# A change to a kernel

A Trainium2 kernel in raw Bass. Each change is traced through the code before it is run; then its result is given, and at the end why.

## The inputs

From the reference program:

~~~python
D_MODEL = 1024
BATCH = 1
SEQ = 256
DEPTH = 2
N_HEADS_ATTN = 8
HEAD_DIM = 64
N_KV_GROUPS = 2
HEADS_PER_GROUP = N_HEADS_ATTN // N_KV_GROUPS
D_ATTN = N_HEADS_ATTN * HEAD_DIM
D_KV = N_KV_GROUPS * HEAD_DIM
D_CONV = D_MODEL - D_ATTN
CONV_WIDTH = 3
CMP_BLOCK = 32
CMP_STRIDE = 16
CMP_OVERLAP = CMP_BLOCK // CMP_STRIDE
CMP_HIDDEN = 256
SEL_BLOCK = 64
SEL_RATIO = SEL_BLOCK // CMP_STRIDE
N_SELECT = 16
WINDOW = 512
Q_BLOCK = 128
ROPE_THETA = 500000.0
ROPE_DIM = HEAD_DIM // 4
D_FF = 2816
N_GATES = 3 * N_HEADS_ATTN
D_IN_PROJ = D_ATTN + 6 * D_KV + N_GATES + 3 * D_CONV
EPS = 1e-6
NEG_INF = -1e30
FORCE_SCORE = 1e9
MAX_POS_OFFSET = 1024
SCALE = 1.0 / math.sqrt(HEAD_DIM)
DEPTH_2 = 1
GRID_W = 64
CTX_LEN = 256
N_MOD = 6
F_GROUPS = 8
F_GROUP_DIM = 128
F_WIDTH = F_GROUPS * F_GROUP_DIM
D_INNER = 2 * D_MODEL
N_HEADS = D_INNER // HEAD_DIM
N_GROUPS = 4
HEADS_PER_GROUP_2 = N_HEADS // N_GROUPS
D_STATE = 128
BC_WIDTH = N_GROUPS * D_STATE
CONV_K = 5
CHUNK = 128
def setup_inputs(seed=0):
    out = dict(first_inputs(seed))
    for name, value in second_inputs(seed + 1).items():
        if name != "x":
            out[name + "_2"] = value
    return out
def setup_inputs(seed=0):
    import zlib
    import numpy as np
    out = dict(_drawn_inputs(seed))
    spreads = {}
    factors = {'cmp_pe_k': 8.0,
     'cmp_pe_v': 3.398,
     'ctx_2': 8.0,
     'c_ctx_2': 6.061,
     'b_mod_2': 3.707,
     'norm1_w_2': 7.136,
     'norm2_w_2': 3.548,
     'conv_b_2': 8.0,
     'd_skip_2': 64.0,
     'ssd_norm_w_2': 8.0,
     'b_router_2': 8.0,
     'b_gate_up_2': 8.0,
     'b_down_2': 42.027}
    for name, (base, spread) in spreads.items():
        noise = np.random.default_rng([zlib.crc32(name.encode()), seed]).standard_normal(out[name].shape)
        drawn = base * np.exp(spread * noise) if base else spread * noise
        out[name] = __import__('jax').numpy.asarray(drawn.astype(out[name].dtype))
    for name, factor in factors.items():
        out[name] = (out[name] * factor).astype(out[name].dtype)
    return out
~~~

## The kernel

This version passes the check below. Parts that the changes do not touch are left out, as marked.

~~~python
import numpy as np
import concourse.bass as bass
from concourse import mybir
F32 = mybir.dt.float32
F32R = mybir.dt.float32r
I32 = mybir.dt.int32
U32 = mybir.dt.uint32
ALU = mybir.AluOpType
ACT = mybir.ActivationFunctionType
AX = mybir.AxisListType
P = 128
SEQ = 256
# ... lines 13 to 47 left out
SHARED = {name: sem for sem, names in {
# ... lines 49 to 51 left out
    "second_dve": "mod_T tap cx_lo acs_lo acs_wide dt xw_c xw h1 h_decayed decay yo y_sum y z_mul AB_even uT_lo y_lo hx_lo g0 gated mix mix_lo o_gained",
    "second_act": "conv_silu tap_first cx_hi acs_hi turn_out softplus d_exp h0 cbT dec_exp z_out z_silu gate AB_odd uT_hi y_hi hx_hi g_out mix_hi masks",
# ... lines 54 to 76 left out
    def at(self, name, *key, back=0):
        sem, n = self.sem(name), self.known.get((name, key), 1)
        return sem, self.value(name, n, back)
# ... lines 80 to 115 left out
def constants():
# ... lines 117 to 119 left out
    c["ident"] = np.eye(P)
# ... lines 121 to 130 left out
def constants_2():
# ... lines 132 to 139 left out
    c["before"] = (i[:, None] < i[None, :]).astype(np.float32)
# ... lines 141 to 153 left out
    at, off = {}, 0
    for k, v in c.items():
        at[k] = (off, v.shape[1])
        off += v.shape[1]
    return at, np.concatenate([v.astype(np.float32) for v in c.values()], axis=1)
# ... lines 159 to 175 left out
        self.h, self.k, self.width, self.chunk, self.j, self.buf, self.after = h, k, width, chunk, j, buf, after
class Chunk:
    def __init__(self, c, src, kt, width, slot, before):
        self.c, self.src, self.kt, self.width, self.slot, self.before, self.halves = c, src, kt, width, slot, before, []
        self.j0 = 0
class Kernel:
    def __init__(self, nc, t, known):
# ... lines 183 to 191 left out
        self.bank = [nc.alloc_psum_tensor(f"bank{i}", [P, 512], F32) for i in range(8)]
# ... lines 193 to 199 left out
        self.work, self.work_r = self.both("work", WORK)
# ... lines 201 to 204 left out
        self.ident = self.const("ident")
# ... lines 206 to 210 left out
        at = self.nc.sbuf_base
# ... lines 212 to 217 left out
    def plan_stream(self):
# ... lines 219 to 235 left out
        last_2 = self.in_slot[2].before if len(self.in_slot[2].halves) == 1 else self.in_slot[2]
# ... lines 237 to 266 left out
    def add_chunk(self, src, kt, width, split, by_column=False):
# ... lines 268 to 281 left out
    def sp_stream(self):
        sp, up = self.nc.sync, self.s.up
        for ch in self.chunks:
            for j in range(0 if ch.halves else -(-ch.kt * ch.width // HALF)):
                if ch.before:
                    sp.wait_ge(*self.free_at(ch.before, ch.j0 + j))
                cols = slice(j * HALF, min((j + 1) * HALF, ch.kt * ch.width))
                to = slice(ch.j0 * HALF + cols.start, ch.j0 * HALF + cols.stop)
                sp.dma_start(self.ring[ch.slot][:, to], ch.src[:, cols]).then_inc(
                    *up(f"dma_ring{ch.slot}_{ch.j0 + j}", ch.c))
            for half in ch.halves:
                if ch.before:
                    sp.wait_ge(*self.free_at(ch.before, half.j))
# ... lines 295 to 307 left out
        act, at, up = self.nc.scalar, self.s.at, self.s.up
# ... lines 309 to 319 left out
        dve, at, up = self.nc.vector, self.s.at, self.s.up
# ... lines 321 to 329 left out
        pool, at, up = self.nc.gpsimd, self.s.at, self.s.up
# ... lines 331 to 335 left out
    def pe_take(self, wait=True):
# ... lines 337 to 354 left out
    def pe_wide(self, actT, banks, freed, turned=None):
        pe, at, up = self.nc.tensor, self.s.at, self.s.up
        k0 = 0
        while k0 < KD:
            half, w = self.pe_take()
            for m in range(MT):
# ... lines 361 to 364 left out
                for k in range(half.k):
                    mm = self.matmul3(self.bank[banks[m]][:, 0:half.width], actT,
                                      (slice(None), k0 + k, slice(m * P, (m + 1) * P)), w, (slice(None), k),
# ... lines 368 to 371 left out
    def pe_first(self, st, banks):
        pe, at, up = self.nc.tensor, self.s.at, self.s.up
        parts = [self.pe_take(wait=False) for j in range(2)]
        first, second = self.tiles_in
        for m in self.tiles_in:
            for j, (half, w) in enumerate(parts):
                out = self.bank[banks[m]][:, 0:half.width]
                tokens = slice(m * P, (m + 1) * P)
# ... lines 380 to 395 left out
        pe, at, up = self.nc.tensor, self.s.at, self.s.up
# ... lines 397 to 411 left out
    def pe_deep_part(self, actT, k_at, k_first, m, h, w, k, k_last=None):
        self.mm = self.matmul3(self.bank[2 * m + h][:, :], actT, (slice(None), k_at, slice(m * P, (m + 1) * P)),
                               w, (slice(None), k, slice(h * 512, (h + 1) * 512)), k_at == k_first, k_at == k_last)
    def pe_last(self, actT, k0, st, part_ready, inside=None):
        pe, at, up = self.nc.tensor, self.s.at, self.s.up
# ... lines 417 to 441 left out
        act, at, up = self.nc.scalar, self.s.at, self.s.up
# ... lines 443 to 448 left out
        pool, at, up = self.nc.gpsimd, self.s.at, self.s.up
# ... lines 450 to 455 left out
        pool, at, up = self.nc.gpsimd, self.s.at, self.s.up
# ... lines 457 to 462 left out
        act, at, up = self.nc.scalar, self.s.at, self.s.up
# ... lines 464 to 467 left out
        dve, at, up = self.nc.vector, self.s.at, self.s.up
# ... lines 469 to 471 left out
    def pe_turn(self, st, src, kt, waits):
        pe, at, up = self.nc.tensor, self.s.at, self.s.up
        for w in waits:
            pe.wait_ge(*at(*w))
        for q in range(kt // 2):
# ... lines 477 to 479 left out
            for k in (0, 1):
                for m in range(MT):
                    tr = pe.transpose(self.bank[b][:, k * SEQ + m * P:k * SEQ + (m + 1) * P],
                                      src[:, m, (2 * q + k) * P:(2 * q + k + 1) * P], self.ident)
            tr.then_inc(*up("turned", st, q))
    def act_turn_hi(self, st, gain, dst, kt):
        act, at, up = self.nc.scalar, self.s.at, self.s.up
# ... lines 487 to 498 left out
        dve, at, up = self.nc.vector, self.s.at, self.s.up
# ... lines 500 to 512 left out
    def pe_turn_x(self, st, m, h):
        pe, at, up = self.nc.tensor, self.s.at, self.s.up
        pe.wait_ge(*(at("x_new", self.turn_after[st], m, h) if self.turn_after[st] else at("dma_first", 0)))
        for k in range(4):
            tr = pe.transpose(self.bank[4 + 2 * m + h][:, k * P:(k + 1) * P],
                              self.x[:, m, (4 * h + k) * P:(4 * h + k + 1) * P], self.ident)
        tr.then_inc(*up("turned", st, m, h))
    def act_turn_x(self, st, gain, m, h):
        act, at, up = self.nc.scalar, self.s.at, self.s.up
# ... lines 522 to 526 left out
    def dve_turn_x(self, st, gain, m, h):
        dve, at, up = self.nc.vector, self.s.at, self.s.up
        dve.wait_ge(*at("turn_hi", st, m, h))
        for k in range(4):
            to = (slice(None), 4 * h + k, slice(m * P, (m + 1) * P))
# ... lines 532 to 536 left out
        act, at, up = self.nc.scalar, self.s.at, self.s.up
# ... lines 538 to 551 left out
        pool, at, up = self.nc.gpsimd, self.s.at, self.s.up
# ... lines 553 to 558 left out
    def dve_joint(self, st):
        dve, at, up = self.nc.vector, self.s.at, self.s.up
        dve.wait_ge(*at("dma_row", st))
        for m in self.tiles:
            for h in range(2):
                cols = slice(h * 512, (h + 1) * 512)
# ... lines 565 to 568 left out
            for h in range(2):
                cols = slice(h * 512, (h + 1) * 512)
# ... lines 571 to 592 left out
        at = self.layer * N_LAYER_COLS + LAYER_COLS[name][0]
        return self.cols[:, at:at + 8]
    def pool_ffn(self, st, before, post_row):
        if before:
            self.nc.gpsimd.wait_ge(*self.s.at("x_new", before, self.tiles_in[1], 1))
# ... lines 598 to 602 left out
    def pe_ffn(self, st):
        pe, at, up = self.nc.tensor, self.s.at, self.s.up
        if not self.before:
# ... lines 606 to 608 left out
        def hidden_turned(i, width):
            pe.wait_ge(*at("hid", st, i, MT - 1))
            for j2 in range(0, width // P, 2):
# ... lines 612 to 615 left out
                for j in (0, 1):
                    for m in range(MT):
                        tr = pe.transpose(self.bank[b][:, j * SEQ + m * P:j * SEQ + (m + 1) * P],
                                          self.hid[i % 2][:, m, (j2 + j) * P:(j2 + j + 1) * P], self.ident)
                tr.then_inc(*up("hid_turned", st, q))
        for i in range(N_GU):
            if i == 0 and self.before:
# ... lines 623 to 640 left out
    def act_ffn(self, st):
        act, at, up = self.nc.scalar, self.s.at, self.s.up
        if not self.before:
# ... lines 644 to 659 left out
        for i in range(N_GU + 1):
# ... lines 661 to 674 left out
            if i == 1 and not self.before:
# ... lines 676 to 678 left out
                act.copy(self.causal_r[:, 0:P], self.ident)
# ... lines 680 to 695 left out
    def dve_ffn(self, st):
        dve, at, up = self.nc.vector, self.s.at, self.s.up
        if not self.before:
# ... lines 699 to 707 left out
        if not self.before:
# ... lines 709 to 749 left out
    def ffn(self, st, before, pre, post_row, following):
        self.ffn_views()
        self.st, self.last_ffn = st, following is None
        self.before, self.gain, self.next = before, self.gain_of(pre), following
        self.tiles_in, self.tiles = (1, 0) if before and before[0] == "m" else (0, 1), (0, 1)
        self.gate_done, self.up_done = [None] * (N_GU + 1), [None] * (N_GU + 1)
        self.pool_ffn(st, before, post_row)
# ... lines 757 to 760 left out
        act, at, up = self.nc.scalar, self.s.at, self.s.up
# ... lines 762 to 768 left out
        for which in range(2):
# ... lines 770 to 773 left out
        dve, at, up, last = self.nc.vector, self.s.at, self.s.up, self.s.last
# ... lines 775 to 788 left out
        for which, quarter in ((0, 0.25), (1, 0.0)):
# ... lines 790 to 806 left out
        dve, up, last = self.nc.vector, self.s.up, self.s.last
# ... lines 808 to 816 left out
    def mixer_views(self):
        at = [0]
# ... lines 819 to 841 left out
        at[0] = scratch
# ... lines 843 to 850 left out
        self.units = [(b, m, g) for m in (1, 0) for b in range(2) for g in range(G)]
    def pool_mixer(self, st, before, post_row, conv_row):
        pool, at, up = self.nc.gpsimd, self.s.at, self.s.up
        pool.wait_ge(*at("x_new", before, 1, 1))
# ... lines 855 to 872 left out
    def head_rows(self, h):
        return slice(64 * (h % 2), 64 * (h % 2) + 64)
    def pe_turned(self, srcs, b, name, *key):
        for i, src in enumerate(srcs):
            for m in range(MT):
                tr = self.nc.tensor.transpose(self.bank[b][:, i * SEQ + m * P:i * SEQ + (m + 1) * P], src(m), self.ident)
        tr.then_inc(*self.s.up(name, *key))
    def pe_scores(self, st, i):
        pe, at, up, bank = self.nc.tensor, self.s.at, self.s.up, self.bank
        b, m, g = self.units[i]
# ... lines 883 to 897 left out
    def pe_turn_p(self, st, i):
        pe, at, up, bank = self.nc.tensor, self.s.at, self.s.up, self.bank
        b, m, g = self.units[i]
        pe.wait_ge(*at("p", st, i))
        for half in range(2):
# ... lines 903 to 906 left out
            for hh in (2 * half, 2 * half + 1):
                for kb in range(m + 1):
                    tr = pe.transpose(bank[4 + half][:, ((hh % 2) * 2 + kb) * P:((hh % 2) * 2 + kb + 1) * P],
                                      self.sc[i % 2][:, hh, kb * P:(kb + 1) * P], self.ident)
            tr.then_inc(*up("p_turned", st, i, half))
    def pe_values(self, st, i):
        pe, at, up = self.nc.tensor, self.s.at, self.s.up
        b, m, g = self.units[i]
# ... lines 915 to 924 left out
    def pe_mixer(self, st):
        pe, at, up, bank, ident = self.nc.tensor, self.s.at, self.s.up, self.bank, self.ident
# ... lines 927 to 980 left out
    def pe_bg(self, st, m):
        pe, at, up = self.nc.tensor, self.s.at, self.s.up
# ... lines 983 to 985 left out
        for j, (half, w) in enumerate(self.bg_parts):
            for k in range(half.k):
                mm = self.matmul3(self.bank[7][:, :], self.xT, (slice(None), 4 * j + k, slice(m * P, (m + 1) * P)), w,
                                  (slice(None), k), j == 0 and k == 0, j == 1 and k == 3)
# ... lines 990 to 994 left out
    def pe_turn_part(self, st, src, b):
        pe, up = self.nc.tensor, self.s.up
        for q in range(2):
            for k in (0, 1):
                for m in range(MT):
                    tr = pe.transpose(self.bank[b + q][:, k * SEQ + m * P:k * SEQ + (m + 1) * P],
                                      src[:, m, (2 * q + k) * P:(2 * q + k + 1) * P], self.ident)
            tr.then_inc(*up("turned", st, q))
    def pe_turn_u(self, st):
        pe, at = self.nc.tensor, self.s.at
# ... lines 1005 to 1008 left out
    def pe_turn_o(self, st, m):
        pe, at, up = self.nc.tensor, self.s.at, self.s.up
# ... lines 1011 to 1014 left out
        for k in range(4):
            tr = pe.transpose(self.bank[6 + k // 2][:, k % 2 * SEQ + m * P:k % 2 * SEQ + (m + 1) * P],
                              self.o[:, m, k * P:(k + 1) * P], self.ident)
        tr.then_inc(*up("turned", (st, "o"), m))
    def pe_out_u(self, st, j):
        pe, at, up = self.nc.tensor, self.s.at, self.s.up
# ... lines 1021 to 1032 left out
        pe, at, up, bank = self.nc.tensor, self.s.at, self.s.up, self.bank
# ... lines 1034 to 1044 left out
    def pe_compressed_turn(self, st):
        pe, at, up = self.nc.tensor, self.s.at, self.s.up
        pe.wait_ge(*at("cmp_hid", st))
        pe.wait_ge(*at("z", st, 5, 0))
        for hb in range(2):
            tr = pe.transpose(self.bank[7][:, hb * 64:(hb + 1) * 64], self.hid_c[0:64, hb * P:(hb + 1) * P],
                              self.ident[0:64, 0:64])
        tr.then_inc(*up("cmp_turned", st))
    def pe_compressed_kv(self, st):
        pe, at, up, bank = self.nc.tensor, self.s.at, self.s.up, self.bank
# ... lines 1055 to 1064 left out
        pe, at, up, bank = self.nc.tensor, self.s.at, self.s.up, self.bank
# ... lines 1066 to 1075 left out
    def pe_compressed_p(self, st):
        pe, at, up = self.nc.tensor, self.s.at, self.s.up
        pe.wait_ge(*at("mod_copied", self.mod_at + 2))
        pe.wait_ge(*at("cmp_p", st))
        for m in range(MT):
            tr = pe.transpose(self.bank[7][:, m * P:(m + 1) * P], self.s_c[:, m].rearrange("p a b n -> p (a b n)"),
                              self.ident)
        tr.then_inc(*up("cmp_p_turned", st))
    def pe_compressed_o(self, st, m):
        pe, at, up = self.nc.tensor, self.s.at, self.s.up
# ... lines 1086 to 1090 left out
        pe, at, up, bank = self.nc.tensor, self.s.at, self.s.up, self.bank
# ... lines 1092 to 1105 left out
        pe, at, up, bank = self.nc.tensor, self.s.at, self.s.up, self.bank
# ... lines 1107 to 1117 left out
        dve, at, up = self.nc.vector, self.s.at, self.s.up
# ... lines 1119 to 1124 left out
        dve, at, up = self.nc.vector, self.s.at, self.s.up
# ... lines 1126 to 1131 left out
    def act_exps(self, st, i):
        act, at, up = self.nc.scalar, self.s.at, self.s.up
        b, m, g = self.units[i]
# ... lines 1135 to 1146 left out
        act, up = self.nc.scalar, self.s.up
# ... lines 1148 to 1150 left out
        act, at = self.nc.scalar, self.s.at
# ... lines 1152 to 1157 left out
        act, at, up = self.nc.scalar, self.s.at, self.s.up
# ... lines 1159 to 1162 left out
    def act_mixer(self, st):
        act, at, up, bank = self.nc.scalar, self.s.at, self.s.up, self.bank
# ... lines 1165 to 1194 left out
        for i in range(8):
            b, m, g = self.units[i]
# ... lines 1197 to 1231 left out
        act, at, up = self.nc.scalar, self.s.at, self.s.up
# ... lines 1233 to 1237 left out
        act, at, up = self.nc.scalar, self.s.at, self.s.up
# ... lines 1239 to 1244 left out
    def dve_turn_o(self, st, m):
        dve, at, up = self.nc.vector, self.s.at, self.s.up
        dve.wait_ge(*at("turn_hi", (st, "o"), m))
        for k in range(4):
            to = (slice(None), k, slice(m * P, (m + 1) * P))
# ... lines 1250 to 1253 left out
        dve, at, up = self.nc.vector, self.s.at, self.s.up
# ... lines 1255 to 1258 left out
        act, at, up = self.nc.scalar, self.s.at, self.s.up
# ... lines 1260 to 1268 left out
        dve, at, up = self.nc.vector, self.s.at, self.s.up
# ... lines 1270 to 1277 left out
    def dve_max(self, st, i):
        dve, at, up = self.nc.vector, self.s.at, self.s.up
        b, m, g = self.units[i]
# ... lines 1281 to 1287 left out
    def dve_values(self, st, i):
        dve, at, up, last = self.nc.vector, self.s.at, self.s.up, self.s.last
        b, m, g = self.units[i]
# ... lines 1291 to 1307 left out
        dve, at, up = self.nc.vector, self.s.at, self.s.up
# ... lines 1309 to 1315 left out
    def dve_mixer(self, st):
        dve, at, up, last, bank = self.nc.vector, self.s.at, self.s.up, self.s.last, self.bank
# ... lines 1318 to 1359 left out
        for i in range(8):
            b, m, g = self.units[i]
# ... lines 1362 to 1408 left out
        dve, at, up = self.nc.vector, self.s.at, self.s.up
# ... lines 1410 to 1415 left out
        dve, at, up = self.nc.vector, self.s.at, self.s.up
# ... lines 1417 to 1421 left out
        dve, at, up, last, att = self.nc.vector, self.s.at, self.s.up, self.s.last, self.att
# ... lines 1423 to 1437 left out
        dve, at, up, last, att = self.nc.vector, self.s.at, self.s.up, self.s.last, self.att
# ... lines 1439 to 1454 left out
        pool, at, up, last = self.nc.gpsimd, self.s.at, self.s.up, self.s.last
# ... lines 1456 to 1466 left out
        dve, at, up = self.nc.vector, self.s.at, self.s.up
# ... lines 1468 to 1470 left out
    def mixer(self, st, before, post_row, conv_row, following):
        self.mixer_views()
        self.before, self.next = before, following
# ... lines 1474 to 1476 left out
        self.pool_mixer(st, before, post_row, conv_row)
# ... lines 1478 to 1480 left out
    def second_views(self):
# ... lines 1482 to 1490 left out
        at = -(-(1024 + n2 + N_COLS_2) // 32) * 32
# ... lines 1492 to 1497 left out
        self.acs_wide = [view(self.split[N_HI - 1], d * 1024, 8, P) for d in range(2)]
        self.g1, self.g2 = self.row, self.cols
        self.ctx = w(20480, MT, D)
        self.src = [w(14336, KD, SEQ), view(self.ring[2], 0, KD, SEQ)]
# ... lines 1502 to 1508 left out
        self.T = [{k: w(12032 + 128 * i, MT, 2, NH2) for i, k in enumerate(("dt", "dA", "acs", "dX"))},
                  {k: w(12736 + 128 * i, MT, 2, NH2)
                   for i, k in enumerate(("dt", "dA", "acs", "dX", "d_in", "d_all", "nb"))}]
# ... lines 1512 to 1541 left out
        self.units = [(d, m, g) for g in range(NG2) for d, m in ((0, 0), (1, 1), (0, 1), (1, 0))]
# ... lines 1543 to 1549 left out
        pool, up, t = self.nc.gpsimd, self.s.up, self.t
# ... lines 1551 to 1554 left out
    def act_context_norm(self):
        act, at, up = self.nc.scalar, self.s.at, self.s.up
# ... lines 1557 to 1560 left out
        for src, dst in ((self.ident, self.ident_r), (self.con["neg_f"], self.neg_r[0]), (self.con["neg_b"], self.neg_r[1]),
                         (self.con["group_of"], self.group_r)):
            i = act.copy(dst, src)
        i.then_inc(*up("masks", 0))
    def dve_gains(self):
        dve, at, up = self.nc.vector, self.s.at, self.s.up
# ... lines 1567 to 1573 left out
    def pe_turn_whole(self, st, src, waits):
        pe, at, up = self.nc.tensor, self.s.at, self.s.up
        for w in waits:
            pe.wait_ge(*at(*w))
        for q in range(KD // 2):
            for k in (0, 1):
                for m in range(MT):
                    tr = pe.transpose(self.bank[4 + q][:, k * SEQ + m * P:k * SEQ + (m + 1) * P],
                                      src[:, m, (2 * q + k) * P:(2 * q + k + 1) * P], self.ident)
            tr.then_inc(*up("turned", st, q))
    def act_turn_even(self, st, gain, shift, dst):
        act, at, up = self.nc.scalar, self.s.at, self.s.up
# ... lines 1586 to 1592 left out
        dve, at, up = self.nc.vector, self.s.at, self.s.up
# ... lines 1594 to 1609 left out
        act, at, up = self.nc.scalar, self.s.at, self.s.up
# ... lines 1611 to 1614 left out
        pe, at = self.nc.tensor, self.s.at
# ... lines 1616 to 1619 left out
        dve, at, up = self.nc.vector, self.s.at, self.s.up
# ... lines 1621 to 1627 left out
    def conv_turns(self, n):
        return self.blocks[n][0] != "C"
    def conv_at(self, n):
        return self.s.at("half_used", self.conv_half[n]) if n % 2 else self.s.at("conv_mm", n)
    def pe_conv(self, n):
        pe, at, up = self.nc.tensor, self.s.at, self.s.up
# ... lines 1634 to 1637 left out
        if n >= 5:
            pe.wait_ge(*at("tap", n - 3))
        elif n >= 3:
            pe.wait_ge(*at("hout", self.before, 0, n - 3))
        if n == 8:
            pe.wait_ge(*at("turn_even", "x1", 1))
        elif n in (0, 24):
            pe.wait_ge(*at("hx_lo" if n else "cx_lo", 0))
        x, cols = self.conv_src(n), slice(n % 2 * P, (n % 2 + 1) * P)
        for k in range(KD):
            for i, (y, z) in enumerate(((0, 0), (0, 1), (1, 0))):
                mm = pe.matmul(self.conv_bank(n)[:, 0:SEQ], w[y][:, k, cols], x[z][:, k, :], start=k == 0 and i == 0,
                               stop=k == KD - 1 and i == 2)
# ... lines 1651 to 1665 stand in the diff
        wt = self.conv_w[:, self.blocks[n][3]]
        act.wait_ge(*self.conv_at(n))
        if n >= 3:
            act.wait_ge(*at("conv_turned" if self.conv_turns(n - 3) else "conv_silu", n - 3))
        act.activation(self.acc[n % 3], self.conv_bank(n)[:, 0:SEQ], ACT.Identity, scale=wt[:, 2:3],
                       bias=wt[:, 5:6]).then_inc(*up("tap_first", n))
    def act_conv(self, n):
        act, at, up = self.nc.scalar, self.s.at, self.s.up
        kind, a, j, block = self.blocks[n]
        act.wait_ge(*at("tap", n))
        dst = {"B": self.BT, "C": self.CT}[kind][a][:, j, :] if kind in "BC" else self.acc[n % 3]
        act.activation(dst, self.acc[n % 3], ACT.Silu).then_inc(*up("conv_silu", n))
    def act_conv_turn(self, n):
        act, at, up = self.nc.scalar, self.s.at, self.s.up
# ... lines 1680 to 1686 stand in the diff
        if kind == "Xc" and a >= 2:
            act.wait_ge(*at("xw_c", a - 2))
        dst = {"Bc": lambda: self.Bc[a][:, :, cols], "Xc": lambda: self.Xc[a % 2][:, :, cols],
               "X": lambda: self.X[:, :, a * 512 + j * P:a * 512 + (j + 1) * P]}[kind]()
        act.copy(dst, src[:, 0:SEQ].rearrange("p (t n) -> p t n", t=MT)).then_inc(*up("turn_out", n))
    def dve_conv(self, n):
        dve, at, up, last = self.nc.vector, self.s.at, self.s.up, self.s.last
        kind, a, j, block = self.blocks[n]
        acc, src, wt = self.acc[n % 3], self.conv_bank(n), self.conv_w[:, block]
        dve.wait_ge(*at("tap_first", n))
        for tap in (0, 1, 3, 4):
            s = tap - 2
            to = acc[:, max(0, -s):SEQ - max(0, s)]
            if tap:
                dve.wait_ge(*last("tap"))
            dve.scalar_tensor_tensor(to, src[:, max(0, s):SEQ - max(0, -s)], wt[:, tap:tap + 1], to, ALU.mult,
                                     ALU.add).then_inc(*(up("tap", n) if tap == 4 else up("tap")))
# ... lines 1704 to 1714 left out
    def pe_cumsum(self, s):
        pe, at, up, bank = self.nc.tensor, self.s.at, self.s.up, self.bank
        dA = self.T[s]["dA"]
# ... lines 1718 to 1723 left out
    def pe_acs_turned(self):
        pe, at, up = self.nc.tensor, self.s.at, self.s.up
        dA = self.T[1]["dA"]
        pe.wait_ge(*at("dt", "ends", 1))
        for m in range(MT):
            for part in range(2):
                rows = slice(64 * m + 32 * part, 64 * m + 32 * part + 32)
# ... lines 1731 to 1734 left out
        act, at, up = self.nc.scalar, self.s.at, self.s.up
        act.wait_ge(*at("acs_turned", 0))
        act.copy(self.acs_T, self.bank[5][:, 0:2 * P].rearrange("p (d n) -> p d n", d=2)).then_inc(*up("acs_hi", 0))
    def dve_acs_lo(self):
        dve, at, up = self.nc.vector, self.s.at, self.s.up
        dve.wait_ge(*at("acs_hi", 0))
        for m in range(MT):
            rows = slice(64 * m + 32, 64 * m + 64)
            dve.tensor_tensor(self.acs_T[rows], self.bank[5][rows, 0:2 * P].rearrange("p (d n) -> p d n", d=2),
                              self.acs_T[rows].bitcast(F32), ALU.subtract).then_inc(*up("acs_lo", m))
    def dve_acs_wide(self, d):
        dve, at, up = self.nc.vector, self.s.at, self.s.up
# ... lines 1747 to 1749 left out
        dve.tensor_tensor(self.acs_wide[d], spread(self.acs_T[:, d].bitcast(F32), 1, 8),
                          self.con["head_of"].unsqueeze(2).broadcast_to([P, 8, P]), ALU.mult).then_inc(*up("acs_wide", d))
    def act_softplus(self, s):
        act, at, up, last = self.nc.scalar, self.s.at, self.s.up, self.s.last
        tmp = self.tmp2
        act.wait_ge(*at("dt", "raw", s))
        act.activation(tmp, flat(self.T[s]["dt"]), ACT.Abs).then_inc(*up("softplus"))
# ... lines 1757 to 1762 left out
    def act_dt(self, s):
        act, at, up = self.nc.scalar, self.s.at, self.s.up
        T = self.T[s]
        act.wait_ge(*at("dt", "ends", s))
        if s:
            act.activation(flat(T["nb"]), flat(T["nb"]), ACT.Ln).then_inc(*up("d_exp"))
            act.activation(flat(T["d_in"]), flat(T["acs"]), ACT.Exp).then_inc(*up("d_exp"))
            act.activation(flat(T["d_all"]), flat(T["d_all"]), ACT.Exp).then_inc(*up("d_exp"))
        act.activation(flat(T["dX"]), flat(T["dX"]), ACT.Exp).then_inc(*up("d_exp", s))
    def dve_dt_raw(self, s):
        dve, up = self.nc.vector, self.s.up
        dve.wait_ge(*self.raw_at(self.dt_chunk[s]))
        dve.tensor_tensor(self.T[s]["dt"].rearrange("p t d h -> p t (d h)"),
                          self.bank[5][:, 256:384].rearrange("p (t n) -> p t n", t=MT),
                          spread(self.col2["dt_bias"], 1, MT), ALU.add).then_inc(*up("dt", "raw", s))
    def dve_dt_step(self, s):
        dve, at, up, last = self.nc.vector, self.s.at, self.s.up, self.s.last
        T = self.T[s]
        dtf = flat(T["dt"])
# ... lines 1782 to 1786 left out
        dve.scalar_tensor_tensor(T["dA"].rearrange("p t d h -> p t (d h)"), T["dt"].rearrange("p t d h -> p t (d h)"),
                                 -1.0, spread(self.a_neg, 1, MT), ALU.mult, ALU.mult).then_inc(*up("dt", "dA", s))
    def dve_dt_ends(self, s):
        dve, at, up, last = self.nc.vector, self.s.at, self.s.up, self.s.last
        T, total = self.T[s], self.bank[5][:, 128:256].rearrange("p (t d h) -> p t d h", t=MT, d=2)
        dve.wait_ge(*at("cumsum", s))
        dve.tensor_copy(flat(T["acs"]), self.bank[5][:, 0:128]).then_inc(*up("dt"))
        if s:
            dve.tensor_copy(flat(T["d_all"]), self.bank[5][:, 128:256]).then_inc(*up("dt"))
            dve.tensor_scalar(flat(T["nb"]), flat(T["dt"]), 1e-30, None, ALU.max).then_inc(*up("dt"))
        dve.wait_ge(*last("dt"))
        dve.tensor_tensor(T["dX"], total, T["acs"], ALU.subtract).then_inc(*(up("dt", "ends", s) if s else up("dt")))
        if s == 0:
            dve.wait_ge(*last("dt"))
            for d, t in ((0, 0), (1, 1)):
                i = dve.tensor_tensor(T["dX"][:, t, d], T["dX"][:, t, d], total[:, 1 - t, d], ALU.add)
            i.then_inc(*up("dt", "ends", s))
    def dve_dt_last(self, s):
        dve, at, up = self.nc.vector, self.s.at, self.s.up
        T = self.T[s]
        dve.wait_ge(*at("d_exp", s))
        if s:
            dve.tensor_tensor(flat(T["nb"]), flat(T["nb"]), flat(T["acs"]), ALU.subtract).then_inc(*up("dt", "nb"))
        dve.tensor_tensor(flat(T["dX"]), flat(T["dX"]), flat(T["dt"]), ALU.mult).then_inc(*up("dt", "dX", s))
# ... lines 1811 to 1814 left out
    def pe_state_ctx(self, g):
# ... lines 1816 to 1820 left out
        for d in range(2):
            if g:
                pe.wait_ge(*at("h0", d, g - 1))
# ... lines 1824 to 1827 left out
    def act_state_ctx(self, g):
        act, at, up = self.nc.scalar, self.s.at, self.s.up
        for d in range(2):
            act.wait_ge(*at("state_c", d, g))
            act.copy(self.h_st[d][:, g * 512:(g + 1) * 512], self.bank[6 + d][:, :]).then_inc(*up("h0", d, g))
    def dve_xw_ctx(self, g):
        dve, at, up = self.nc.vector, self.s.at, self.s.up
        dve.wait_ge(*at("turn_out", 11 + 4 * g))
        dve.wait_ge(*at("dt", "dX", 0))
        if g:
            dve.wait_ge(*at("state_c", 1, g - 1))
        for d in range(2):
            for t in range(MT):
                i = dve.tensor_tensor(self.heads8(self.xw_c[d][t]), self.heads8(self.Xc[g % 2][:, t, :]),
                                      self.by_head(self.T[0]["dX"], t, d, g), ALU.mult)
        i.then_inc(*up("xw_c", g))
    def x_after(self, m):
        return ("x_new", self.before, m, 1)
    def pe_projections(self):
        pe, at = self.nc.tensor, self.s.at
        for n in range(56):
            if n == 12:
                pe.wait_ge(*at("turn_even", "x1", 5))
                pe.wait_ge(*at("turn_odd", "x1", 7))
                self.pe_dt(1)
            self.pe_conv(n)
            if n in (0, 27):
                self.pe_cumsum(n // 24)
            if n == 7:
                self.pe_turn_whole("x1", self.x1s, [("scaled0", "x1"), ("scaled1", "x1"), ("dt", "ends", 0)])
            if n == 33:
# ... lines 1859 to 1864 stand in the diff
        self.pe_conv_turn(55)
    def act_projections(self):
        act, at, up = self.nc.scalar, self.s.at, self.s.up
        for n in range(56):
            self.act_conv_first(n)
            if n == 1:
                self.act_dt(0)
            if n:
                self.act_conv(n - 1)
            if n >= 3 and self.conv_turns(n - 3):
                self.act_conv_turn(n - 3)
# ... lines 1876 to 1886 left out
                self.act_turn_even("x1", self.gain1[:, 0], self.mod_T[:, 0, :, 0], self.src[1])
            elif n == 24:
                self.act_softplus(1)
            elif n == 29:
                self.act_dt(1)
            if n == 35:
                self.act_acs_hi()
            if n in (18, 22, 26, 30):
                self.act_state_ctx((n - 18) // 4)
            if n == 13:
                act.wait_ge(*at("turn_odd", "x1", 7))
                act.wait_ge(*self.raw_at(self.dt_chunk[1]))
                act.copy(self.hx[0], self.src[1]).then_inc(*up("hx_hi", 0))
        self.act_conv(55)
        self.act_conv_turn(53)
        self.act_conv_turn(54)
        self.act_conv_turn(55)
    def dve_projections(self):
        dve, at, up = self.nc.vector, self.s.at, self.s.up
        for n in range(56):
            self.dve_conv(n)
            if n % 2 == 0 and n // 2 + 2 not in POOL_HALVES:
                self.dve_split(1)
            if n == 0:
                self.dve_dt_ends(0)
            elif n == 2:
                self.dve_dt_last(0)
            elif n == 23:
# ... lines 1915 to 1935 left out
    def pool_projections(self):
# ... lines 1937 to 1941 left out
        pool.wait_ge(*at("h0", 0, 3))
        pool.wait_ge(*at("h0", 1, 3))
        for g in range(NG2):
            pool.wait_ge(*at("turn_out", 43 + 4 * g))
            skip = self.col2["d_skip"][:, 8 * g:8 * g + 8].unsqueeze(2).broadcast_to([P, 8, HD2])
            for m in range(MT):
                cols = slice(g * 512, (g + 1) * 512)
                pool.tensor_tensor(self.heads8(self.y[:, m, cols]), self.heads8(self.X[:, m, cols]), skip,
                                   ALU.mult).then_inc(*up("y_skip", m, g))
    def pe_piece(self, p):
# ... lines 1952 to 1956 left out
        if p == 0:
            pe.wait_ge(*at("hx_lo", 0))
        if j == 0:
            pe.wait_ge(*(at("z_out", c - 1, m) if c else at("tap", 54 + m)))
        for k in range(4):
            mm = self.matmul3(self.bank[m][:, :], self.hx, (slice(None), 4 * j + k, slice(m * P, (m + 1) * P)), w,
                              (slice(None), k), j == 0 and k == 0, j == 1 and k == 3)
        if m:
            mm.then_inc(*up("half_used", half.h))
# ... lines 1966 to 1979 stand in the diff
        for half in range(2):
            if u:
                pe.wait_ge(*at("dec_exp", u - 1, half))
            pe.matmul(bank[2 + half][:, :].rearrange("p (h l) -> p h l", h=4), self.ident_r, spread(self.neg_r[d], 1, 4),
                      start=True, stop=False)
# ... lines 1985 to 1990 stand in the diff
            pe.wait_ge(*at("h1", u - 2))
        pe.matmul(bank[5][:, :], self.CT[d][:, g, tok], self.h_st[d][:, g * 512:(g + 1) * 512], start=True,
                  stop=True).then_inc(*up("off", u))
        if u % 4 < 2:
            pe.wait_ge(*at("xw", u))
            if u >= 4 or u % 4:
                pe.wait_ge(*at("h1", u - 1 if u % 4 else u - 3))
            pe.matmul(bank[7][:, :], self.B[:, d, g * P:(g + 1) * P], self.xw, start=True, stop=True).then_inc(*up("state", u))
        for p in self.pieces[u] if u else ():
            self.pe_piece(p)
        if u:
            pe.wait_ge(*at("y_sum", u - 1))
        for half in range(2):
            pe.wait_ge(*at("decay", u, half))
            for hh in range(4):
                h = 4 * half + hh
                mm = pe.matmul(bank[6][:, h * HD2:(h + 1) * HD2], self.dec[half][:, hh, :],
                               self.X[:, m, g * 512 + h * HD2:g * 512 + (h + 1) * HD2], start=True, stop=True)
        mm.then_inc(*up("diag", u))
    def act_unit(self, u):
        act, at, up, bank = self.nc.scalar, self.s.at, self.s.up, self.bank
        d, m, g = self.units[u]
        nb = self.T[1]["nb"]
        act.wait_ge(*at("cb", u))
        if u >= 2:
            act.wait_ge(*at("decay", u - 2, 1))
        act.copy(self.cbT[u % 2], bank[4][:, 0:P]).then_inc(*up("cbT", u))
        for half in range(2):
            act.wait_ge(*at("seg", u, half))
            if u == 0:
                act.wait_ge(*at("dt", "nb"))
            for hh in range(4):
                h = 8 * g + 4 * half + hh
                i = act.activation(self.dec[half][:, hh, :], bank[2 + half][:, hh * P:(hh + 1) * P], ACT.Exp,
                                   bias=nb[:, m, d, h:h + 1])
            i.then_inc(*up("dec_exp", u, half))
        if u + 1 < 16:
            self.act_split(-(-self.pieces[u + 1].stop // 2) + self.first_piece - self.act_half)
        else:
            self.act_split(1)
        for p in self.pieces[u]:
            c, j, m = p // 4, p // 2 % 2, p % 2
            if j:
                act.wait_ge(*(at(*self.piece_done[c]) if m else at("z_mm", c)))
                dst = self.z[:, m, c * 512:(c + 1) * 512] if c < 4 else self.U[m][:, (c - 4) * 512:(c - 3) * 512]
                act.copy(dst, bank[m][:, :]).then_inc(*up("z_out", c, m))
    def dve_unit(self, u):
        dve, at, up, bank = self.nc.vector, self.s.at, self.s.up, self.bank
        d, m, g = self.units[u]
        T, cols = self.T[1], slice(g * 512, (g + 1) * 512)
        if u % 4 < 2:
            if u:
                dve.wait_ge(*at("state", u - 1 if u % 4 else u - 3))
            else:
                dve.wait_ge(*at("turn_out", 55))
            dve.tensor_tensor(self.heads8(self.xw), self.heads8(self.X[:, m, cols]), self.by_head(T["dX"], m, d, g),
# ... lines 2047 to 2050 left out
        dve.tensor_tensor(self.heads8(self.yo), self.heads8(bank[5][:, :]), self.by_head(T["d_in"], m, d, g),
# ... lines 2052 to 2062 left out
        if u % 4 < 2:
            hs = self.h_st[d][:, cols]
            dve.tensor_tensor(self.heads8(hs), self.heads8(hs), self.by_head(T["d_all"], m, d, g),
# ... lines 2066 to 2080 left out
    def pe_dense(self):
# ... lines 2082 to 2097 left out
        for i, part in enumerate((2, 5)):
            for h in range(2):
                for k in range(4):
                    mm = pe.matmul(bank[4 + 2 * i + h][:, k * P:(k + 1) * P],
                                   self.mod_T[:, part, 4 * h + k, 0:1].broadcast_to([P, P]), self.ident,
# ... lines 2103 to 2119 left out
        for m in range(MT):
            for h in range(2):
# ... lines 2122 to 2124 left out
                for k in range(4):
                    tr = pe.transpose(bank[4 + 2 * m + h][:, k * P:(k + 1) * P],
                                      self.mix[:, m, (4 * h + k) * P:(4 * h + k + 1) * P], self.ident)
                tr.then_inc(*up("mix_turned", m, h))
# ... lines 2129 to 2132 left out
    def pe_y_turned(self, qs):
        pe, at, up = self.nc.tensor, self.s.at, self.s.up
        for q in qs:
            pe.wait_ge(*(at("y_lo", q - 4) if q >= 4 else at("uT_lo", 4 + q)))
            for k in (0, 1):
                for m in range(MT):
                    tr = pe.transpose(self.bank[4 + q % 4][:, k * SEQ + m * P:k * SEQ + (m + 1) * P],
                                      self.y[:, m, (2 * q + k) * P:(2 * q + k + 1) * P], self.ident)
            tr.then_inc(*up("y_turned", q))
    def pe_tiles(self, actT, kt, bank0, ready, first):
        pe, at, up = self.nc.tensor, self.s.at, self.s.up
        k0 = 0
        while k0 < kt:
            half, w = self.pe_take()
            for m in range(MT):
                for k in range(half.k):
                    if ready(m, k0 + k):
                        pe.wait_ge(*at(*ready(m, k0 + k)))
                    for h in range(2):
                        mm = self.matmul3(self.bank[bank0 + 2 * m + h][:, :], actT,
                                          (slice(None), k0 + k, slice(m * P, (m + 1) * P)),
                                          w, (slice(None), k, slice(h * 512, (h + 1) * 512)),
# ... lines 2155 to 2223 left out
    def dve_dense(self):
# ... lines 2225 to 2254 left out
        for m in range(MT):
            for h in range(2):
                cols = slice(h * 512, (h + 1) * 512)
                dve.tensor_tensor(g0[:, m, cols], g0[:, m, cols], bank[2 * m + h][:, :], ALU.mult).then_inc(*up("g0", m, h))
        self.dve_split(8)
        def mixed(m, h):
            cols = slice(h * 512, (h + 1) * 512)
# ... lines 2262 to 2268 left out
        def turned_lo(m, h):
            dve.wait_ge(*at("mix_hi", m, h))
            to = (slice(None), slice(4 * h, 4 * h + 4), slice(m * P, (m + 1) * P))
# ... lines 2272 to 2283 left out
        for m in range(MT):
            dve.wait_ge(*(at(*self.o_done) if m else at("first_tile", "w_o")))
            for h in range(2):
                cols = slice(h * 512, (h + 1) * 512)
                dve.tensor_tensor(self.ob[:, m, cols], bank[2 * m + h][:, :], self.g1[:, cols],
                                  ALU.mult).then_inc(*up("o_gained", m, h))
            for h in range(2):
                cols = slice(h * 512, (h + 1) * 512)
# ... lines 2292 to 2304 left out
    def pe_second(self):
        self.pe_projections()
        for u in range(16):
            self.pe_unit(u)
        self.pe_dense()
    def act_second(self):
        self.act_projections()
        for u in range(16):
            self.act_unit(u)
# ... lines 2314 to 2322 left out
    def second(self, before):
        self.before = before
# ... lines 2325 to 2355 left out
    def bias_rows(self, m, h):
        return slice(64 * h + 32 * m, 64 * h + 32 * m + 32)
# ... lines 2358 to 2386 left out
    def pe_router(self):
        pe, at, up, bank = self.nc.tensor, self.s.at, self.s.up, self.bank
        pe.wait_ge(*at("shifted", 0))
        for m in range(MT):
            for h in range(2):
                pe.wait_ge(*at("x_new", "second", m, h))
                for k in range(4):
                    tr = pe.transpose(bank[4 + 2 * m + h][:, k * P:(k + 1) * P],
                                      self.x[:, m, (4 * h + k) * P:(4 * h + k + 1) * P], self.ident)
                tr.then_inc(*up("turned", "h2", m, h))
# ... lines 2397 to 2411 left out
        for m in range(MT):
            for h in range(2):
                pe.matmul(bank[4 + 2 * m + h][:, :], self.ident, self.x[:, m, h * 512:(h + 1) * 512], start=True,
# ... lines 2415 to 2417 left out
        pe.matmul(bank[2][:, 0:64], con["before"], flat(M), start=True, stop=False)
        pe.matmul(bank[2][:, 32:64], con["ones"], M[:, 0, :], start=False, stop=True).then_inc(*up("counts", 0))
        pe.matmul(bank[3][:, 0:64], con["ones"], flat(M), start=True, stop=True).then_inc(*up("counts", 1))
    def pe_b_down(self):
        pe, at, up, bank = self.nc.tensor, self.s.at, self.s.up, self.bank
        pe.wait_ge(*at("route", "W"))
        for m in range(MT):
            for h in range(2):
                tr = pe.matmul(bank[2][self.bias_rows(m, h), 0:P], self.W[:, m, :], self.ident, start=True, stop=True)
        tr.then_inc(*up("W_turned", 0))
# ... lines 2428 to 2456 left out
    def dve_router(self):
# ... lines 2458 to 2495 left out
        self.dve_choose(slice(0, 1), "first")
# ... lines 2497 to 2516 left out
    def dve_rounds(self):
        dve, up, last = self.nc.vector, self.s.up, self.s.last
        for r in range(1, ROUNDS):
            cols = slice(r * N_EXP, (r + 1) * N_EXP)
# ... lines 2521 to 2566 left out
    def pe_scatter(self, name, stop):
        for m in range(MT):
            for h in range(2):
                rows = slice(h * SLOTS, (h + 1) * SLOTS)
# ... lines 2571 to 2581 left out
    def pe_expert(self):
# ... lines 2583 to 2597 left out
        for m in range(MT):
            tr = pe.transpose(bank[2][:, m * P:(m + 1) * P], self.PW[:, m, :], self.ident)
        tr.then_inc(*up("PW_turned", 0))
        pe.wait_ge(*at("a", 0))
        for j in range(4):
            tr = pe.transpose(bank[3][:, j * P:(j + 1) * P], self.a[:, j * P:(j + 1) * P], self.ident)
        tr.then_inc(*up("a_turned", 0))
# ... lines 2605 to 2634 left out
    def dve_expert_gain(self):
        dve, at, up = self.nc.vector, self.s.at, self.s.up
        dve.wait_ge(*at("g_out", 5, 1))
        for h in range(2):
            rows = slice(h * SLOTS, (h + 1) * SLOTS)
# ... lines 2640 to 2644 left out
    def before_experts(self):
# ... lines 2646 to 2655 left out
        self.dve_weigh(slice(0, 1), slice(0, 1), "first")
# ... lines 2657 to 2676 left out
    def experts(self):
# ... lines 2678 to 2681 left out
        before = dict(s.n)
# ... lines 2683 to 2689 left out
        with nc.Fori(0, rounds * N_EXP - 1, engines=(nc.sync.engine,)) as turn:
            s.loop(turn)
            s.base = before
# ... lines 2693 to 2698 left out
    def pe_end(self):
# ... lines 2700 to 2708 left out
        for m in range(MT):
            for h in range(2):
                rows = slice(h * SLOTS, (h + 1) * SLOTS)
# ... lines 2712 to 2723 left out
    def dve_end(self):
        dve, at, up = self.nc.vector, self.s.at, self.s.up
        dve.wait_ge(*at("dma_row", "end"))
        for m in range(MT):
            r = self.stat[:, 12 + m:13 + m]
            dve.wait_ge(*at("rstd", "end", m))
            for h in range(2):
                cols = slice(h * 512, (h + 1) * 512)
# ... lines 2732 to 2741 left out
    def sp_end(self):
        sp, at, up, t = self.nc.sync, self.s.at, self.s.up, self.t
        for m in range(MT):
            for h in range(2):
                cols = slice(h * 512, (h + 1) * 512)
# ... lines 2747 to 2764 left out
    def build(self):
# ... lines 2766 to 2773 left out
        before = [None, *stages]
        self.turn_after = dict(zip(stages, before))
        for i, st in enumerate(stages):
            self.layer = layer = st[1]
            following = (stages[i + 1], gains[stages[i + 1]]) if i + 1 < len(stages) else None
            if st[0] == "m":
                self.mixer(st, before[i], t["rows1"][layer, 1], t["conv1"][layer], following)
# ... lines 2781 to 2783 left out
            self.ffn(st, before[i], ("ffn1_pre", "ffn2_pre")[st[2]], t["rows1"][layer, 2 * st[2]], following)
# ... lines 2785 to 2816 left out
def per_partition(v):
    return v.reshape(-1, P).T
def lay_out_1(i):
# ... lines 2820 to 2842 left out
    return {
        "x": np.ascontiguousarray(i["x"][0]),
        "positions": np.ascontiguousarray(i["positions"][0].reshape(MT, P).T),
# ... lines 2846 to 2918 left out
~~~

## The check

Each version is built for the chip and then run in the instruction-level simulator with its race detector on. The run must end, and the outputs must be finite and agree with the reference within bounds. A version can fail by a data race, a semaphore race, a deadlock, NaN or inf, wrong values, a read of memory that it has not written, or a refusal by the build. The simulator fills memory that was never written with NaN and refuses most reads of bytes that still belong to an earlier tile.

## Change 1, to the kernel above

~~~diff
--- before.py
+++ after.py
@@ -1651,15 +1651,17 @@
         mm.then_inc(*(up("half_used", half.h) if n % 2 else up("conv_mm", n)))
         if n >= 2 and self.conv_turns(n - 2):
             self.pe_conv_turn(n - 2)
+    def turn_bank(self, n):
+        return self.bank[2 + n % 2 if n < 54 else 6 + n % 2]
     def pe_conv_turn(self, n):
         pe, at, up = self.nc.tensor, self.s.at, self.s.up
         kind, a, j, block = self.blocks[n]
         pe.wait_ge(*at("conv_silu", n))
-        before = [i for i in range(n) if i % 2 == n % 2 and self.conv_turns(i)]
+        before = [i for i in range(n) if i % 2 == n % 2 and self.conv_turns(i)] if n < 54 else [53]
         pe.wait_ge(*(at("turn_out", before[-1]) if before else at("hout", self.before, 1, n)))
         for t in range(1 if kind == "B" else MT):
             src = self.BT[a][:, j, a * P:(a + 1) * P] if kind == "B" else self.acc[n % 3][:, t * P:(t + 1) * P]
-            tr = pe.transpose(self.bank[2 + n % 2][:, t * P:(t + 1) * P], src, self.ident)
+            tr = pe.transpose(self.turn_bank(n)[:, t * P:(t + 1) * P], src, self.ident)
         tr.then_inc(*up("conv_turned", n))
     def act_conv_first(self, n):
         act, at, up = self.nc.scalar, self.s.at, self.s.up
@@ -1680,7 +1682,7 @@
         kind, a, j, block = self.blocks[n]
         act.wait_ge(*at("conv_turned", n))
         cols = slice(j * P, (j + 1) * P)
-        src = self.bank[2 + n % 2]
+        src = self.turn_bank(n)
         if kind == "B":
             act.copy(self.B[:, a, cols], src[:, 0:P]).then_inc(*up("turn_out", n))
             return
@@ -1859,6 +1861,7 @@
                 self.pe_acs_turned()
             if n in (17, 21, 25, 29):
                 self.pe_state_ctx((n - 17) // 4)
+        self.pe_decays(0)
         self.pe_piece(0)
         self.pe_conv_turn(54)
         self.pe_piece(1)
@@ -1966,14 +1969,15 @@
             self.piece_done[c] = "half_used", half.h
         elif j:
             mm.then_inc(*up("z_mm", c))
-    def pe_unit(self, u):
+    def pe_decays(self, u):
         pe, at, up, bank = self.nc.tensor, self.s.at, self.s.up, self.bank
         d, m, g = self.units[u]
         tok = slice(m * P, (m + 1) * P)
         if u:
             pe.wait_ge(*at("cbT", u - 1))
         else:
-            for w in (("turn_out", 54), ("turn_out", 55), ("dt", "dX", 1), ("masks", 0), ("h0", 0, 3), ("h0", 1, 3), ("acs_wide", 1)):
+            for w in (("tap", 53), ("turn_out", 53), ("turn_out", 52), ("masks", 0), ("h0", 0, 3), ("h0", 1, 3),
+                      ("acs_wide", 1)):
                 pe.wait_ge(*at(*w))
         pe.matmul(bank[4][:, 0:P], self.BT[d][:, g, tok], self.CT[d][:, g, tok], start=True, stop=True).then_inc(
             *up("cb", u))
@@ -1985,6 +1989,15 @@
             rows = slice(64 * m, 64 * m + 64)
             pe.matmul(bank[2 + half][:, :].rearrange("p (h l) -> p h l", h=4), self.group_r[rows, g:g + 1].broadcast_to([64, P]),
                       self.acs_wide[d][rows, 4 * half:4 * half + 4], start=False, stop=True).then_inc(*up("seg", u, half))
+    def pe_unit(self, u):
+        pe, at, up, bank = self.nc.tensor, self.s.at, self.s.up, self.bank
+        d, m, g = self.units[u]
+        tok = slice(m * P, (m + 1) * P)
+        if u:
+            self.pe_decays(u)
+        else:
+            for w in (("turn_out", 54), ("turn_out", 55), ("dt", "dX", 1)):
+                pe.wait_ge(*at(*w))
         if u:
             pe.wait_ge(*at("yo", u - 1))
         if u % 4 >= 2:
~~~

### Trace

**Step 1. The hunks.**
- Hunk 1 adds `turn_bank(n)`: banks 2/3 below 54, bank 6 for n=54, bank 7 for n=55. For those two turns `before` becomes `[53]`. The transposes write `turn_bank(n)`.
- Hunk 2: ACT's `act_conv_turn` reads the same `turn_bank(n)`.
- Hunk 3: `self.pe_decays(0)` is issued before `pe_piece(0)`, turn 54, `pe_piece(1)` and turn 55.
- Hunk 4: the head of `pe_unit` becomes `pe_decays`. For u=0 it waits `tap 53`, `turn_out 53`, `turn_out 52`, `masks`, `h0` and `acs_wide`. It writes bank 4 (`cb`) and banks 2, 3 (`seg`).
- Hunk 5: the remaining `pe_unit` calls `pe_decays(u)` for u>0. For u=0 it waits `turn_out 54`, `turn_out 55` and `dt dX 1`.

**Step 2. Do writer and reader agree on the turn bank?** Turn 52 gives 52 % 2 = 0, so bank 2; turn 53 gives bank 3; turn 54 gives bank 6; turn 55 gives bank 7. The PE writes `self.turn_bank(n)[:, t * P:(t + 1) * P]` and ACT reads `src = self.turn_bank(n)` after `conv_turned n`. Columns 0:256 are written for t = 0, 1 and `src[:, 0:SEQ]` is read. These are X blocks, since `turn_out 43 + 4g` for g=3 is 55, so `conv_turns` is true for 52 to 55 and every awaited `turn_out` has an increment.

**Step 3. Are banks 6 and 7 free when turns 54 and 55 write them?** Earlier printed uses are `pe_turn_whole` at n=7 (banks 4 to 7) and the context state, read by ACT as `self.bank[6 + d]` with `up("h0", d, g)`, g=3 at n=30. The x1 turn's readers are awaited at n=12 through `turn_even 5` and `turn_odd 7`. `pe_decays(0)` sits earlier on the PE queue and waits `h0 0 3` and `h0 1 3`. Also, `turn_out 53` follows n=30 on ACT, whose queue is strict FIFO. No reader of banks 6 or 7 remains.

**Step 4. Who writes banks 6 and 7 next?** In `pe_unit(0)` the state goes to bank 7 and the diagonal matmuls to bank 6. Before both stand `("turn_out", 54), ("turn_out", 55)`. ACT has read both turns by then. Bank 5 (`off`) is written after the same waits, and `acs_wide` already lies behind the reads of bank 5 by `acs_hi` and `acs_lo`.

**Step 5. Are banks 4, 2 and 3 free for the early `cb` and `seg`?** Bank 2 last held turn 52, released by `turn_out 52`; bank 3 held turn 53, released by `turn_out 53`. Turns 54 and 55 no longer go there. `conv_bank` is left out. `pe_piece` puts piece m in bank m after `tap 54 + m`, so conv 54 and 55 appear to hold banks 0 and 1. Conv 8 waits for the reader of x1's turn in bank 4, and 8 % 3 = 53 % 3 = 2, so conv 53 appears to hold bank 4. Its readers are `tap_first 53` on ACT and the taps on DVE. The last tap increments `tap 53`, which is awaited. Even if bank 4 had another earlier conv, `turn_out 53` stands after `act_conv(55)` on ACT, hence after tap 55, so every conv bank has been read.

**Step 6. Are the operands of the early matmuls written?** `cb` reads `BT[0][:, 0, 0:128]` and `CT[0]`. Both come from `act_conv`, with increments of `conv_silu` that share `second_act` with `turn_out`. All of them precede `turn_out 53` on ACT. `seg` reads `ident_r`, `neg_r` and `group_r`, covered by `masks 0`, and `acs_wide[0]`, written by DVE before `acs_wide 1` if d runs upward; those calls are left out, and the wait itself is unchanged. Neither matmul reads dX, so delaying `dt dX 1` to the rest of `pe_unit(0)` loses nothing: its user `xw` comes after.

**Step 7. Does the early wait on `turn_out 53` form a cycle?** On ACT the tail is `act_conv_first(55)`, `act_conv(54)`, `act_conv_turn(52)`, then `act_conv(55)` and `act_conv_turn(53)`. `act_conv_first(55)` needs conv 55, issued before `pe_decays(0)`. `act_conv(55)` needs `tap 55`, which DVE gives after `tap_first 55`. `act_conv_turn(53)` needs `conv_turned 53`, issued inside `pe_conv(55)`. No printed link needs a piece or turn 54.

**Step 8. Could a split ahead of `turn_out 53` need the half that pieces 0 and 1 release?** That half's `half_used` rises only in `pe_piece(1)`, which waits `tap 55`. On DVE, whatever precedes `tap 55` cannot need it: the passing version would then have closed a cycle itself. On ACT, lines 1876 to 1886 are left out. At n=54 the split on DVE reaches half 54/2 + 2 = 29, and half 28 is the one of pieces 0 and 1; needing half 28 freed for half 29 would mean one slot only. `acs_wide` sits in `split[N_HI - 1]`, and lines 1747 to 1749 and its call are left out. `act_acs_hi` at n=35 suggests it comes long before the pieces. This remains unseen, without a printed cycle.

**Step 9. Does the earlier `cb 0`/`seg 0` let some engine run ahead?** The waits on them are in `act_unit(0)`, which ACT reaches after `act_conv_turn(55)`. That waited `conv_turned 55`, issued on the PE after both pieces and turn 54. The TensorE page of the Trainium skill states that matmuls complete in program order. So `cbT` and `dec` are still written after the PE has read `acc` and `hx`. `dve_unit(0)` begins with `turn_out 55`, and its later decay work follows that.

**Step 10. Turns 54 and 55 and the later trips.** Turn 54 waits `conv_silu 54` and `turn_out 53`; ACT provides both without needing `cb`. Turn 55 is alike. Then ACT copies 54 and 55, and `pe_unit(0)` goes on. For u=1, `pe_decays(1)` waits `cbT 0`, then `dec_exp 0, half` before overwriting each of banks 2 and 3. For u=15 the waits are `cbT 14` and `dec_exp 14`. `d, m, g`, `tok` and `bank` are bound again in `pe_unit`; `rows` is used only in `pe_decays`. `pe_decays(0)` is called once, since u=0 takes the other branch.

**Step 11. Semaphore counts.** PE increments of `cb` and `seg` now precede `half_used`, `conv_turned 54` and `conv_turned 55`. Values come from `self.known.get((name, key), 1)` by name and key, and increments on the PE remain in queue order. The code of `value` is left out; the keys awaited are all still incremented. ACT and DVE issue order is unchanged.

**Step 12. Weighing.** No printed line leads to a fault. The riskiest new access is `seg 0` into bank 3 before turns 54 and 55, closed by `("turn_out", 53)` together with the move of those turns to banks 6 and 7. The residual risk is a deadlock through the unseen waits of `acs_wide` or a split on ACT. The forecast is a pass.

Verdict before the run: it passes the check (chance of passing: 87 in 100).

### Result

The version passed the check.

## Why change 1 passed

A near version failed with a data race:

~~~text
RaceCondition: Single-core race (core 0)
WRITE(work) without proper synchronization with prior op READ(work) which is PE instruction #6442, but this WRITE is only synchronized with PE instructions through #6429.
Prior Instruction I-10696 :  PE Matmult wait:S[second_act]>=181 out=[dt.float32@bank7_set:[[512, 128], [1, 128]]] in=[dt.float32@consts_set:[[512, 128], [1, 128]], dt.float32@work_set+11520:[[23456, 128], [1, 128]]] start_tensor_calc=True stop_tensor_calc=True is_transpose=True tile_size=(128, 128) tile_position=(0, 0) 
[cut]
~~~

From that version to this one:

~~~diff
--- before.py
+++ after.py
@@ -1901,8 +1901,7 @@
                 act.wait_ge(*self.raw_at(self.dt_chunk[1]))
                 act.copy(self.hx[0], self.src[1]).then_inc(*up("hx_hi", 0))
+        self.act_conv(55)
         self.act_conv_turn(53)
-        self.act_conv(55)
         self.act_conv_turn(54)
-        self.act_decays(0)
         self.act_conv_turn(55)
     def dve_projections(self):
@@ -2022,5 +2021,5 @@
                                self.X[:, m, g * 512 + h * HD2:g * 512 + (h + 1) * HD2], start=True, stop=True)
         mm.then_inc(*up("diag", u))
-    def act_decays(self, u):
+    def act_unit(self, u):
         act, at, up, bank = self.nc.scalar, self.s.at, self.s.up, self.bank
         d, m, g = self.units[u]
@@ -2039,10 +2038,4 @@
                                    bias=nb[:, m, d, h:h + 1])
             i.then_inc(*up("dec_exp", u, half))
-    def act_unit(self, u):
-        act, at, up, bank = self.nc.scalar, self.s.at, self.s.up, self.bank
-        d, m, g = self.units[u]
-        nb = self.T[1]["nb"]
-        if u:
-            self.act_decays(u)
         if u + 1 < 16:
             self.act_split(-(-self.pieces[u + 1].stop // 2) + self.first_piece - self.act_half)
~~~

The risky spot is the scratch that turn 55 still reads. `self.pe_decays(0)` now stands on the PE queue before turn 55, so `cb` and `seg` can reach ACT while that transpose still has `acc` to read. ACT answers them with writes of `cbT` and `dec` in `act_unit(0)`. What keeps them apart is ACT's order: `act_unit(0)` follows `act_conv_turn(55)`, which begins with `act.wait_ge(*at("conv_turned", n))`, and that increment sits on turn 55's last transpose.

The near version put `self.act_decays(0)` ahead of `self.act_conv_turn(55)`. The message names the reader: a transpose into bank 7 (only turn 55 goes there at that point) reading `work_set+11520`, likely `acc[1]`, since 55 % 3 = 1. The write was ordered only behind PE #6429, while the read is #6442. The writer is not named; likely it is ACT's `cbT` copy or `dec` activation, with #6429 likely turn 54's last transpose, which `act_conv_turn(54)` had waited for: the twelve matmuls of `pe_piece(1)`, if `matmul3` issues three, would be #6430 to #6441. The views that would show the overlap in `work` are left out.

The rule is in the message: a write must be synchronised with the earlier read of the same bytes. Turns 54 and 55 also stay clear of `seg 0` by `turn_bank`, while `("turn_out", 52)` and `("turn_out", 53)` release banks 2 and 3 from the turns before them.

On a chip. No chip run of this version is shown, and a pass in the simulator leaves that open.

The trace in hindsight. The forecast was right. Step 9 decided it: ACT reaches `act_unit(0)` only after waiting for `conv_turned 55`, which the PE issues after `seg 0`. The near version's run shows that this order is needed.

Recounted: 52 to 55 map to banks 2, 3, 6, 7; 8 % 3 = 53 % 3 = 2; g=3 at n=30; 54/2 + 2 = 29.

Step 5's conv banks, step 6's order of `dve_acs_wide` calls and step 8's splits and half 28 rested on left-out lines or a guess; step 5 had a second ground in `turn_out 53`. The pass settles step 8's deadlock doubt for the simulator only.

To carry over. When matmuls move ahead of other PE work on the queue, check that the engine woken by their early semaphore still waits for the overtaken reads before it overwrites scratch those reads may share.
